# A change to a kernel

A Trainium2 kernel in Tile. Each change is traced through the code before it is run; then its result is given, and at the end why.

## The inputs

From the reference program:

~~~python
D_MODEL = 1024
BATCH = 1
SEQ = 512
DEPTH = 2
DEC_BATCH = 1
DEC_SEQ = 512
PAST_LEN = 128
N_MIXERS = 2
EXPAND = 2
D_INNER = EXPAND * D_MODEL
N_HEADS = 8
DA_HEAD_DIM = D_INNER // (2 * N_HEADS)
DA_V_DIM = 2 * DA_HEAD_DIM
DA_QK_WIDTH = 2 * N_HEADS * DA_HEAD_DIM
DA_IN = 2 * DA_QK_WIDTH + 2 * D_INNER
ROPE_THETA = 10000.0
Q_BLOCK = 128
RET_QK_DIM = D_MODEL // N_HEADS
RET_V_DIM = D_INNER // N_HEADS
RET_QK_WIDTH = N_HEADS * RET_QK_DIM
RET_IN = 2 * RET_QK_WIDTH + 2 * D_INNER
RET_CHUNK = 128
RET_ROT_BASE = 10000.0
N_ATTN_LAYERS = (DEPTH + 1) // 2
N_RET_LAYERS = DEPTH // 2
NORM_EPS = 1e-6
SUBLN_EPS = 1e-5
kernel_name = "diffattn_retnet_bidir_encoder"
_drawn_inputs = setup_inputs
def setup_inputs(seed: int = 0) -> dict:
    key = jax.random.key(seed)
    ks = jax.random.split(key, 16)
    f32 = jnp.float32
    base_decay = jnp.log(-jnp.log1p(-(2.0 ** (-5.0 - jnp.arange(N_HEADS, dtype=f32)))))
    return {
        "x_prompt": jax.random.normal(ks[0], (BATCH, SEQ, D_MODEL), f32),
        "x_sample": jax.random.normal(ks[1], (DEC_BATCH, DEC_SEQ, D_MODEL), f32),
        "norm_g": 1.0 + 0.02 * jax.random.normal(ks[2], (DEPTH, D_MODEL), f32),
        "da_w_in": jax.random.normal(ks[3], (N_ATTN_LAYERS, D_MODEL, DA_IN), f32) * D_MODEL ** -0.5,
        "da_lambda_q1": 0.1 * jax.random.normal(ks[4], (N_ATTN_LAYERS, DA_HEAD_DIM), f32),
        "da_lambda_k1": 0.1 * jax.random.normal(ks[5], (N_ATTN_LAYERS, DA_HEAD_DIM), f32),
        "da_lambda_q2": 0.1 * jax.random.normal(ks[6], (N_ATTN_LAYERS, DA_HEAD_DIM), f32),
        "da_lambda_k2": 0.1 * jax.random.normal(ks[7], (N_ATTN_LAYERS, DA_HEAD_DIM), f32),
        "da_subln_g": 1.0 + 0.02 * jax.random.normal(ks[8], (N_ATTN_LAYERS, DA_V_DIM), f32),
        "da_w_out": jax.random.normal(ks[9], (N_ATTN_LAYERS, D_INNER, D_MODEL), f32) * D_INNER ** -0.5,
        "ret_w_in": jax.random.normal(ks[10], (N_RET_LAYERS, D_MODEL, RET_IN), f32) * D_MODEL ** -0.5,
        "ret_decay_fwd": base_decay[None] + 0.1 * jax.random.normal(ks[11], (N_RET_LAYERS, N_HEADS), f32),
        "ret_decay_bwd": base_decay[None] + 0.1 * jax.random.normal(ks[12], (N_RET_LAYERS, N_HEADS), f32),
        "ret_subln_g": 1.0 + 0.02 * jax.random.normal(ks[13], (N_RET_LAYERS, RET_V_DIM), f32),
        "ret_w_out": jax.random.normal(ks[14], (N_RET_LAYERS, D_INNER, D_MODEL), f32) * D_INNER ** -0.5,
        "final_norm_g": 1.0 + 0.02 * jax.random.normal(ks[15], (D_MODEL,), f32),
    }
def setup_inputs(seed=0):
    import zlib
    import numpy as np
    out = dict(_drawn_inputs(seed))
    spreads = {}
    factors = {'da_lambda_q1': 6.61, 'da_subln_g': 5.263, 'ret_subln_g': 5.626, 'final_norm_g': 2.862}
    for name, (base, spread) in spreads.items():
        noise = np.random.default_rng([zlib.crc32(name.encode()), seed]).standard_normal(out[name].shape)
        drawn = base * np.exp(spread * noise) if base else spread * noise
        out[name] = __import__('jax').numpy.asarray(drawn.astype(out[name].dtype))
    for name, factor in factors.items():
        out[name] = (out[name] * factor).astype(out[name].dtype)
    return out
~~~

## The kernel

This version passes the check below. Lines that stand in the diff are not repeated here, as marked.

~~~python
# ... lines 1 to 3 stand in the diff
import concourse.tile as tile
from concourse import mybir
from concourse._compat import with_exitstack
F32 = mybir.dt.float32
F32R = mybir.dt.float32r
AF = mybir.ActivationFunctionType
ALU = mybir.AluOpType
AX = mybir.AxisListType
P = 128
S = 512
D = 1024
KT = D // P
NT = S // P
NH = 8
NG = 2
DI = 2048
SC = P ** -0.5
# ... lines 21 to 26 stand in the diff
    ctx: ExitStack,
    tc: tile.TileContext,
    x_prompt, x_sample, norm_g, da_w_in, lq1, lk1, lq2, lk2, da_subln_g, da_w_out,
    ret_w_in, decay_fwd, decay_bwd, ret_subln_g, ret_w_out, final_norm_g,
    rope_tab, rot_tab, ident_in, dist_in,
    y_prompt, y_sample,
):
    nc = tc.nc
    xs = (x_prompt, x_sample)
# ... lines 36 to 42 stand in the diff
        cnt[0] += 1
        return f"{s}_{cnt[0]}"
    def raw_t(shape):
        return wk.tile(shape, F32, tag="raw", name=nm("raw"), bufs=3)
    def ws_t(shape):
        return wk.tile(shape, F32R, tag="ws", name=nm("ws"), bufs=4)
    def pj_t():
        return pj.tile([P, S], F32, tag="pj", name=nm("pj"))
    def tmp_t(dt=F32):
        return wk.tile([P, S], F32, tag="sw", name=nm("sw"), bufs=1)
    def col(n=1, tag="c", bufs=2):
        return wk.tile([P, n], F32, tag=tag, name=nm(tag), bufs=bufs)
    ident = cp.tile([P, P], F32, tag="ident", name="ident")
    nc.sync.dma_start(ident, ident_in)
    rows = wk.tile([P, P], F32, tag="on", name="rows")
# ... lines 58 to 73 stand in the diff
    nc.vector.memset(mhalf, -0.5)
    gps = pj_t()
# ... lines 76 to 90 stand in the diff
            h = hh[:, k % 2, :]
# ... lines 92 to 101 stand in the diff
        m = col(n, tag=f"ms{n}")
        nc.vector.tensor_scalar(m, ss, 1.0 / D, eps, op0=ALU.mult, op1=ALU.add)
        r = col(n, tag=f"rstd{n}")
        nc.gpsimd.tensor_tensor(r, m, mhalf[:, 0:n], op=ALU.pow)
        return r
    def load_x(g):
        out = []
        for t in range(NT):
            xt = cp.tile([P, D], F32, tag=f"qk{4 * g + t}", name=nm("xnat"))
# ... lines 111 to 130 stand in the diff
            r = raw_t([P, 4, P])
            nc.sync.dma_start(
                r, w[half * 512:(half + 1) * 512, c0:c0 + P].rearrange("(k p) c -> p k c", p=P))
            s = ws_t([P, 2, 4, P])
            if deint:
                rv = r.rearrange("p k (i two) -> p k two i", two=2)
                hv = s[:, 0].rearrange("p k (two i) -> p k two i", two=2)
                lo = s[:, 1].rearrange("p k (two i) -> p k two i", two=2)
            else:
                rv, hv, lo = r, s[:, 0], s[:, 1]
            nc.scalar.copy(hv, rv)
# ... lines 142 to 148 stand in the diff
            ps = pj_t()
            for k in range(KT):
                for i, (a, b) in enumerate(PASSES):
                    nc.tensor.matmul(
                        ps, ws[k // 4][:, a, k % 4, :], hT[g][:, b, k, :],
# ... lines 154 to 177 stand in the diff
                r, w[q * 256:(q + 1) * 256, c0:c0 + 256].rearrange("(k p) c -> p k c", p=P))
# ... lines 179 to 202 stand in the diff
    def gate_steps(w, c0, e, sg):
        def ev(g, ps):
            th = junk(S)
            nc.scalar.activation(th, ps, AF.Tanh, scale=0.5)
            nc.vector.scalar_tensor_tensor(
                sg[g][:, e, :], th, 1.0, ps, op0=ALU.add, op1=ALU.mult)
        return proj_steps(w, c0 + e * P, ev)
    def run(gen):
        for _ in gen:
            pass
# ... lines 213 to 309 stand in the diff
    ls = cp.tile([P, 2], F32, tag="ls", name="ls")
    nc.vector.tensor_reduce(ls, lp, op=ALU.add, axis=AX.X)
    nc.scalar.activation(ls, ls, AF.Exp)
    neglam = cp.tile([P, 1], F32, tag="neglam", name="neglam")
    nc.vector.tensor_tensor(neglam, ls[:, 1:2], ls[:, 0:1], op=ALU.subtract)
    nc.vector.tensor_scalar(neglam, neglam, -LAMBDA_INIT, None, op0=ALU.add)
    lr = cp.tile([P, 2, NH], F32, tag="lr", name="lr")
    nc.scalar.activation(lr, dec, AF.Exp)
# ... lines 318 to 441 stand in the diff
        mid2 = wk.tile([P, P], F32, tag="on", name=nm("mid2"), bufs=2)
        nc.vector.tensor_scalar(mid, Fd[:, 384:512], 0.0, lr[:, 0, h:h + 1], op0=ALU.max, op1=ALU.mult)
        nc.vector.tensor_scalar(mid2, Fd[:, 384:512], 0.0, lr[:, 1, h:h + 1], op0=ALU.min, op1=ALU.mult)
        nc.vector.tensor_tensor(mid, mid, mid2, op=ALU.add)
# ... lines 446 to 452 stand in the diff
        aTs = {}
        for g in range(NG):
            for j in range(NT):
                s = sc.tile([P, S], F32, tag="sc", name=nm("s2"), bufs=2)
                for i, (a, b) in enumerate(PASSES):
# ... lines 458 to 465 stand in the diff
                nc.vector.tensor_tensor(aT[:, 1, :], t1, aT[:, 0, :].bitcast(F32), op=ALU.subtract)
                aTs[g, j] = aT
                step(fill[g], 2)
# ... lines 469 to 479 stand in the diff
        ons = {}
# ... lines 481 to 507 stand in the diff
_OUTS = [((1, S, D), 'float32'), ((1, S, D), 'float32')]
def _tables():
    import numpy as np
    pos = np.arange(S, dtype=np.float32)[:, None]
    def tab(inv):
        ang = (pos * inv[None, :].astype(np.float32)).astype(np.float32).astype(np.float64)
        c = np.cos(ang).astype(np.float32).T
        s = np.sin(ang).astype(np.float32).T
        return np.ascontiguousarray(np.stack([np.concatenate([c, c]), np.concatenate([s, -s])]))
    half = P // 2
    inv1 = (10000.0 ** (-np.arange(0, P, 2, dtype=np.float64) / P)).astype(np.float32)
    lin = (np.arange(half, dtype=np.float32) / np.float32(half - 1)).astype(np.float64)
    inv2 = np.float32(1.0) / (10000.0 ** lin).astype(np.float32)
    dist = np.arange(896, dtype=np.float32)[None, :] - 384.0 - np.arange(P, dtype=np.float32)[:, None]
    return [("rope", tab(inv1)), ("rot", tab(inv2)), ("ident", np.eye(P, dtype=np.float32)),
            ("dist", np.ascontiguousarray(dist.astype(np.float32)))]
def kernel(**inputs):
    import numpy as _np
    import concourse.bacc as _bacc
    import concourse.tile as _tile
    from concourse import mybir as _mybir
    from concourse.bass_utils import run_bass_kernel_spmd as _run
    nc = _bacc.Bacc("TRN2", target_bir_lowering=False, num_devices=1, dynamic_dma_scratch_size=1024)
    arrays, args = {}, []
    named = [(n, _np.ascontiguousarray(_np.asarray(inputs[n]))) for n in _INS] + _tables()
    for name, a in named:
        arrays[f"in_{name}_dram"] = a
        args.append(nc.dram_tensor(f"in_{name}_dram", a.shape, _mybir.dt.from_np(a.dtype), kind="ExternalInput").ap())
    for i, (shape, dtype) in enumerate(_OUTS):
        dt = _mybir.dt.from_np(_np.dtype(dtype))
        args.append(nc.dram_tensor(f"out_{i}_dram", shape, dt, kind="ExternalOutput").ap())
    with _tile.TileContext(nc) as tc:
        trunk_kernel(tc, *args)
    r = _run(nc, [arrays], core_ids=[0])
    got = tuple(r.results[0][f"out_{i}_dram"] for i in range(len(_OUTS)))
    return got
~~~

## The check

Each version is built for the chip and then run in the instruction-level simulator with its race detector on. The run must end, and the outputs must be finite and agree with the reference within bounds. A version can fail by a data race, a semaphore race, a deadlock, NaN or inf, wrong values, a read of memory that it has not written, or a refusal by the build. The simulator fills memory that was never written with NaN and refuses most reads of bytes that still belong to an earlier tile. Tile gives a tile its slot at its first write; tiles of one tag take their slots in the order in which the code first writes them, while other ready work may be reordered; a deadlock over slots is found when the kernel is built.

## Change 1, to the kernel above

~~~diff
--- before.py
+++ after.py
@@ -1,3 +1,4 @@
+import itertools
 import math
 from contextlib import ExitStack
 import concourse.bass as bass
@@ -21,6 +22,11 @@
 EPS = 1e-6
 SUB_EPS = 1e-5
 LAMBDA_INIT = 0.8 - 0.6 * math.exp(-0.3 * 0)
+MAN = [mybir.EngineType.PE, mybir.EngineType.DVE, mybir.EngineType.Activation]
+FILL = [(2, 2, 0, 0), (0, 2, 0, 0), (0, 1, 0, 0), (0, 2, 0, 0), (0, 1, 0, 0), (0, 2, 0, 1), (0, 1, 0, 1),
+        (0, 2, 0, 0), (2, 2, 0, 0), (4, 0, 1, 0)]
+FILL_LAST = [(0, 3, 0, 0), (0, 2, 0, 0), (0, 1, 0, 0), (0, 1, 0, 0), (0, 1, 0, 1), (0, 0, 0, 1), (0, 1, 0, 1),
+             (0, 1, 0, 1), (1, 1, 1, 0), (0, 2, 0, 0)]
 PASSES = ((0, 0), (0, 1), (1, 0))
 @with_exitstack
 def trunk_kernel(
@@ -36,7 +42,7 @@
     ys = (y_prompt, y_sample)
     cp = ctx.enter_context(tc.tile_pool(name="cp", bufs=1))
     wk = ctx.enter_context(tc.tile_pool(name="wk", bufs=2))
-    pj = ctx.enter_context(tc.tile_pool(name="pj", bufs=4, space=bass.MemoryType.PSUM))
+    pj = ctx.enter_context(tc.tile_pool(name="pj", bufs=3, space=bass.MemoryType.PSUM))
     sc = ctx.enter_context(tc.tile_pool(name="sc", bufs=1, space=bass.MemoryType.PSUM))
     cnt = [0]
     def nm(s):
@@ -58,16 +64,6 @@
     nc.scalar.dma_start(rows[0:16, :], norm_g.rearrange("l (k p) -> (l k) p", p=P))
     nc.scalar.dma_start(rows[16:18, :], da_subln_g.rearrange("l (k p) -> (l k) p", p=P))
     nc.scalar.dma_start(rows[18:20, :], ret_subln_g.rearrange("l (k p) -> (l k) p", p=P))
-    cos = cp.tile([P, S], F32, tag="cos", name="cos1")
-    sin = cp.tile([P, S], F32, tag="sin", name="sin1")
-    nc.scalar.dma_start(cos, rope_tab[0])
-    nc.scalar.dma_start(sin, rope_tab[1])
-    lv = wk.tile([P, 4, P], F32, tag="sw", name="lv", bufs=1)
-    for i, l in enumerate((lq1, lk1, lq2, lk2)):
-        nc.scalar.dma_start(lv[:, i, :], l[0:1, :].partition_broadcast(P))
-    dec = cp.tile([P, 2, NH], F32, tag="dec", name="dec")
-    nc.scalar.dma_start(dec[:, 0, :], decay_fwd[0:1, :].partition_broadcast(P))
-    nc.scalar.dma_start(dec[:, 1, :], decay_bwd[0:1, :].partition_broadcast(P))
     ones = cp.tile([P, P], F32, tag="ones", name="ones")
     nc.vector.memset(ones, 1.0)
     mhalf = cp.tile([P, NT], F32, tag="mhalf", name="mhalf")
@@ -76,15 +72,18 @@
     nc.tensor.transpose(gps[:, 0:20], rows[0:20, :], ident[0:20, 0:20])
     gcol = cp.tile([P, 20], F32, tag="gcol", name="gcol")
     nc.vector.tensor_copy(gcol[:, 0:16], gps[:, 0:16])
-    nc.vector.tensor_scalar(gcol[:, 16:18], gps[:, 16:18], 0.5 * (1.0 - LAMBDA_INIT), None, op0=ALU.mult)
-    nc.vector.tensor_scalar(gcol[:, 18:20], gps[:, 18:20], 0.5, None, op0=ALU.mult)
+    nc.vector.tensor_scalar(gcol[:, 16:18], gps[:, 16:18], 8.0 * (1.0 - LAMBDA_INIT), None, op0=ALU.mult)
+    nc.vector.tensor_scalar(gcol[:, 18:20], gps[:, 18:20], 8.0, None, op0=ALU.mult)
+    hT = {}
+    tabs = {}
     xT = [cp.tile([P, KT, S], F32, tag=f"xT{g}", name=f"xT{g}") for g in range(NG)]
     def bcast_col(R, t, c):
         dg = wk.tile([P, P], F32, tag="on", name=nm("dg"), bufs=2)
         nc.vector.tensor_scalar(dg, ident, c, None, op0=ALU.mult)
         nc.tensor.matmul(R[:, t * P:(t + 1) * P], ones, dg, start=True, stop=True)
-    def make_h(g, layer, R):
-        hT = cp.tile([P, 2, KT, S], F32R, tag=f"hT{g}", name=nm(f"hT{g}"))
+    def normalise(g, layer, R):
+        new_h(g)
+        hg = hT[g]
         for k in range(KT):
             if k % 2 == 0:
                 hh = cp.tile([P, 2, S], F32, tag=f"p{k // 2 % 2}", name=nm("h"))
@@ -92,10 +91,11 @@
             nc.vector.scalar_tensor_tensor(
                 h, xT[g][:, k, :], gcol[:, layer * KT + k:layer * KT + k + 1], R,
                 op0=ALU.mult, op1=ALU.mult)
-            nc.scalar.copy(hT[:, 0, k, :], h)
+            nc.scalar.copy(hg[:, 0, k, :], h)
             eng = nc.gpsimd if k % 2 == 0 else nc.vector
-            eng.tensor_tensor(hT[:, 1, k, :], h, hT[:, 0, k, :].bitcast(F32), op=ALU.subtract)
-        return hT
+            eng.tensor_tensor(hg[:, 1, k, :], h, hg[:, 0, k, :].bitcast(F32), op=ALU.subtract)
+    def new_R():
+        return sc.tile([P, S], F32, tag="sc", name=nm("R"), bufs=2)
     def junk(n):
         return wk.tile([P, n], F32, tag="th", name=nm("junk"), bufs=1)
     def rstd_of(ss, n, eps):
@@ -111,20 +111,27 @@
             nc.sync.dma_start(xt, xs[g][0, t * P:(t + 1) * P, :])
             out.append(xt)
         return out
-    def first_h(g, xnat):
-        R = sc.tile([P, S], F32, tag="sc", name=nm("R"), bufs=2)
-        for t in range(NT):
-            xt = xnat[t]
-            ss = col(1, tag="ssf")
-            jk = cp.tile([P, D], F32, tag="aT0", name=nm("jk"))
-            nc.scalar.activation(jk, xt, AF.Square, accum_out=ss)
-            for i in range(2):
-                ps = sc.tile([P, 4, P], F32, tag=("tp", "o")[i], name=nm("xtp"))
-                for k in range(4):
-                    nc.tensor.transpose(ps[:, k, :], xt[:, (4 * i + k) * P:(4 * i + k + 1) * P], ident)
-                nc.vector.tensor_copy(xT[g][:, 4 * i:4 * i + 4, t * P:(t + 1) * P], ps)
-            bcast_col(R, t, rstd_of(ss, 1, EPS))
-        return make_h(g, 0, R)
+    def load_tab(tab):
+        c = cp.tile([P, S], F32, tag="cos", name=nm("cos"))
+        s = cp.tile([P, S], F32, tag="sin", name=nm("sin"))
+        nc.sync.dma_start(c, tab[0])
+        nc.sync.dma_start(s, tab[1])
+        return c, s
+    def new_h(g):
+        hT[g] = cp.tile([P, 2, KT, S], F32R, tag=f"hT{g}", name=nm(f"hT{g}"))
+    def gain(layer, k):
+        return gcol[:, layer * KT + k:layer * KT + k + 1]
+    def raw_hi(g, layer, k, src):
+        nc.scalar.activation(hT[g][:, 0, k, :], src, AF.Copy, scale=gain(layer, k))
+    def raw_lo(g, layer, k, src):
+        nc.vector.scalar_tensor_tensor(
+            hT[g][:, 1, k, :], src, gain(layer, k), hT[g][:, 0, k, :].bitcast(F32),
+            op0=ALU.mult, op1=ALU.subtract)
+    def scaled_tab(g, R):
+        t = wk.tile([P, 2, S], F32, tag=f"sg{g}", name=nm("tabR"), bufs=1)
+        for i in range(2):
+            nc.vector.tensor_tensor(t[:, i, :], R, tab[i], op=ALU.mult)
+        tabs[g] = t[:, 0, :], t[:, 1, :]
     def load_cols(w, c0, deint=False):
         out = []
         for half in range(2):
@@ -142,7 +149,7 @@
             nc.gpsimd.tensor_tensor(lo, rv, hv.bitcast(F32), op=ALU.subtract)
             out.append(s)
         return out
-    def proj_steps(w, c0, evac, deint=False, piece=6, ws=None):
+    def proj_steps(w, c0, evac, deint=False, piece=3, ws=None, late=None):
         ws = ws or load_cols(w, c0, deint)
         n = 0
         for g in range(NG):
@@ -154,24 +161,30 @@
                         start=(k == 0 and i == 0), stop=(k == KT - 1 and i == 2))
                     n += 1
                     if k == KT - 1 and i == 2:
-                        evac(g, ps)
+                        if late is None:
+                            evac(g, ps)
+                        else:
+                            late[g] = lambda g=g, ps=ps: evac(g, ps)
                     if n % piece == 0:
                         yield
     def proj_T(w, c0, evac, deint=False):
         for _ in proj_steps(w, c0, evac, deint):
             pass
-    def rope(dst, ps):
+    def rope(dst, ps, scaled, g):
+        cos, sin = tabs[g]
         t2 = wk.tile([P, S], F32, tag="sw", name=nm("t2"), bufs=1)
         t1 = wk.tile([P, S], F32, tag="t1", name=nm("t1"), bufs=1)
-        nc.vector.tensor_tensor(t2[0:64, :], ps[64:128, :], sin[64:128, :], op=ALU.mult)
-        nc.vector.tensor_tensor(t2[64:128, :], ps[0:64, :], sin[0:64, :], op=ALU.mult)
-        nc.vector.tensor_tensor(t1, ps, cos, op=ALU.mult)
+        for o, p, tb in ((t2[0:64, :], ps[64:128, :], sin[64:128, :]),
+                         (t2[64:128, :], ps[0:64, :], sin[0:64, :]), (t1, ps, cos)):
+            if scaled:
+                nc.vector.scalar_tensor_tensor(o, p, SC, tb, op0=ALU.mult, op1=ALU.mult)
+            else:
+                nc.vector.tensor_tensor(o, p, tb, op=ALU.mult)
         nc.gpsimd.tensor_tensor(t1, t1, t2, op=ALU.add)
         nc.scalar.copy(dst[:, 0, :], t1)
         nc.gpsimd.tensor_tensor(dst[:, 1, :], t1, dst[:, 0, :].bitcast(F32), op=ALU.subtract)
-    def proj_v(w, c0):
-        vt = [wk.tile([P, 2, NT, 256], F32R, tag=f"v{g}", name=nm("v"), bufs=1) for g in range(NG)]
-        pss = [[pj_t() for _ in range(2)] for _ in range(NG)]
+    def v_weights(w, c0):
+        ws = []
         for q in range(4):
             r = raw_t([P, 2, 256])
             nc.sync.dma_start(
@@ -179,24 +192,25 @@
             s = ws_t([P, 2, 2, 256])
             nc.scalar.copy(s[:, 0], r)
             nc.gpsimd.tensor_tensor(s[:, 1], r, s[:, 0].bitcast(F32), op=ALU.subtract)
-            for kl in range(2):
-                k = 2 * q + kl
-                for g in range(NG):
-                    for t in range(NT):
-                        ps = pss[g][t // 2]
-                        for i, (a, b) in enumerate(PASSES):
-                            nc.tensor.matmul(
-                                ps[:, (t % 2) * 256:(t % 2) * 256 + 256],
-                                hT[g][:, b, k, t * P:(t + 1) * P], s[:, a, kl, :],
-                                start=(k == 0 and i == 0 and t % 2 == 0),
-                                stop=(k == KT - 1 and i == 2), skip_group_check=True)
-        for g in range(NG):
-            for u in range(2):
-                ps = pss[g][u].rearrange("p (t e) -> p t e", t=2)
-                nc.scalar.copy(vt[g][:, 0, 2 * u:2 * u + 2, :], ps)
-                nc.vector.tensor_tensor(
-                    vt[g][:, 1, 2 * u:2 * u + 2, :], ps,
-                    vt[g][:, 0, 2 * u:2 * u + 2, :].bitcast(F32), op=ALU.subtract)
+            ws.append(s)
+        return ws
+    def proj_v(ws, g):
+        vt = wk.tile([P, 2, NT, 256], F32R, tag=f"v{g}", name=nm("v"), bufs=1)
+        pss = [pj_t() for _ in range(2)]
+        for k in range(KT):
+            for t in range(NT):
+                for i, (a, b) in enumerate(PASSES):
+                    nc.tensor.matmul(
+                        pss[t // 2][:, (t % 2) * 256:(t % 2) * 256 + 256],
+                        hT[g][:, b, k, t * P:(t + 1) * P], ws[k // 2][:, a, k % 2, :],
+                        start=(k == 0 and i == 0 and t % 2 == 0),
+                        stop=(k == KT - 1 and i == 2), skip_group_check=True)
+        for u in range(2):
+            ps = pss[u].rearrange("p (t e) -> p t e", t=2)
+            nc.scalar.copy(vt[:, 0, 2 * u:2 * u + 2, :], ps)
+            nc.vector.tensor_tensor(
+                vt[:, 1, 2 * u:2 * u + 2, :], ps,
+                vt[:, 0, 2 * u:2 * u + 2, :].bitcast(F32), op=ALU.subtract)
         return vt
     def new_sg():
         return [wk.tile([P, 2, S], F32, tag=f"sg{g}", name=nm("sg"), bufs=1) for g in range(NG)]
@@ -213,97 +227,202 @@
     def step(gen, n=1):
         for _ in range(n):
             next(gen, None)
-    def norm_o(o, scale_col):
+    def norm_stats(o, scale_col=None):
         ss = col(tag="css")
         if scale_col is None:
-            nc.scalar.activation(junk(256), o, AF.Square, accum_out=ss)
+            nc.scalar.activation(junk(256), o[:, 0:256], AF.Square, accum_out=ss)
         else:
-            nc.scalar.activation(junk(256), o, AF.Square, scale=scale_col, accum_out=ss)
+            nc.scalar.activation(junk(256), o[:, 0:256], AF.Square, scale=scale_col, accum_out=ss)
+        nc.gpsimd.tensor_scalar(ss, ss, 256 * SUB_EPS, None, op0=ALU.add)
         rs = col(tag="crs")
-        nc.gpsimd.tensor_scalar(ss, ss, 256 * SUB_EPS, None, op0=ALU.add)
         nc.gpsimd.tensor_tensor(rs, ss, mhalf[:, 0:1], op=ALU.pow)
+        if scale_col is None:
+            return rs
         rr = col(tag="crr")
-        if scale_col is None:
-            nc.vector.tensor_scalar(rr, rs, 16.0, None, op0=ALU.mult)
-        else:
-            nc.vector.tensor_scalar(rr, rs, scale_col, 16.0, op0=ALU.mult, op1=ALU.mult)
+        nc.gpsimd.tensor_tensor(rr, rs, scale_col, op=ALU.mult)
+        return rr
+    def norm_apply(o, rr):
         on = wk.tile([P, 256], F32, tag="on", name=nm("on"), bufs=2)
-        nc.scalar.activation(on, o, AF.Copy, scale=rr)
+        nc.scalar.activation(on, o[:, 0:256], AF.Copy, scale=rr)
         return on
-    def gate_o(on, sg, oT, t):
-        tp = sc.tile([P, S], F32, tag="tp", name=nm("tpo"))
+    def turn_o(o, on):
         for e in range(2):
-            nc.tensor.transpose(tp[:, e * P:(e + 1) * P], on[:, e * P:(e + 1) * P], ident)
+            nc.tensor.transpose(o[:, 256 + e * P:256 + (e + 1) * P], on[:, e * P:(e + 1) * P], ident)
+    def gate_o(o, sg, oT, t, gc, lo_eng):
         og = wk.tile([P, 2, P], F32, tag="og", name=nm("og"), bufs=1)
-        nc.vector.tensor_tensor(
-            og, tp[:, 0:256].rearrange("p (e q) -> p e q", e=2), sg[:, :, t * P:(t + 1) * P], op=ALU.mult)
+        for e in range(2):
+            nc.vector.scalar_tensor_tensor(
+                og[:, e, :], o[:, 256 + e * P:256 + (e + 1) * P], gcol[:, gc + e:gc + e + 1],
+                sg[:, e, t * P:(t + 1) * P], op0=ALU.mult, op1=ALU.mult)
         hi = oT[:, 0, :, t * P:(t + 1) * P]
         nc.scalar.copy(hi, og)
-        nc.gpsimd.tensor_tensor(oT[:, 1, :, t * P:(t + 1) * P], og, hi.bitcast(F32), op=ALU.subtract)
+        lo_eng.tensor_tensor(oT[:, 1, :, t * P:(t + 1) * P], og, hi.bitcast(F32), op=ALU.subtract)
     def new_oT():
         return [wk.tile([P, 2, 2, S], F32R, tag=f"oT{g}", name=nm("oT"), bufs=1) for g in range(NG)]
-    def out_weights(w, h, gc, q):
+    def out_weights(w, h, q):
         r = raw_t([P, 2, 256])
         nc.sync.dma_start(
             r, w[h * 256:(h + 1) * 256, q * 256:(q + 1) * 256].rearrange("(e p) c -> p e c", p=P))
         s = ws_t([P, 2, 2, 256])
-        for e in range(2):
-            g1 = gcol[:, gc + e:gc + e + 1]
-            nc.scalar.activation(s[:, 0, e, :], r[:, e, :], AF.Copy, scale=g1)
-            nc.vector.scalar_tensor_tensor(
-                s[:, 1, e, :], r[:, e, :], g1, s[:, 0, e, :].bitcast(F32),
-                op0=ALU.mult, op1=ALU.subtract)
+        nc.scalar.copy(s[:, 0], r)
+        nc.gpsimd.tensor_tensor(s[:, 1], r, s[:, 0].bitcast(F32), op=ALU.subtract)
         return s
-    def out_unit(s, q, m, g, oT):
-        dm = 2 * q + m
+    def out_mm(s, m, oTg):
         ps = pj_t()
         n = 0
         for e in range(2):
             for a, b in PASSES:
-                nc.tensor.matmul(ps, s[:, a, e, m * P:(m + 1) * P], oT[g][:, b, e, :],
+                nc.tensor.matmul(ps, s[:, a, e, m * P:(m + 1) * P], oTg[:, b, e, :],
                                  start=(n == 0), stop=(n == 5))
                 n += 1
+        return ps
+    def add_x(g, dm, ps):
         nc.vector.tensor_tensor(xT[g][:, dm, :], ps, xT[g][:, dm, :], op=ALU.add)
-    def out_proj(w, h, gc, oT):
+    def out_proj(w, h, oT, ws):
         for q in range(4):
-            s = out_weights(w, h, gc, q)
-            for m in range(2):
-                for g in range(NG):
-                    out_unit(s, q, m, g, oT)
-    def last_out_steps(ws, wargs, g, oT, after):
-        if not ws:
-            ws.extend(out_weights(*wargs, q) for q in range(4))
+            if len(ws) <= q:
+                ws.append(out_weights(w, h, q))
+            for g in range(NG):
+                for m in range(2):
+                    add_x(g, 2 * q + m, out_mm(ws[q], m, oT[g]))
+    def last_out_steps(w, h, g, oT, ws, res, layer=None):
+        sums = []
+        def take(dm, ps):
+            add_x(g, dm, ps)
+            if layer is not None:
+                if dm == 0:
+                    new_h(g)
+                raw_hi(g, layer, dm, xT[g][:, dm, :])
+                raw_lo(g, layer, dm, xT[g][:, dm, :])
+            sq = wk.tile([P, S], F32, tag=("sw", "th")[dm % 2], name=nm("sq"), bufs=1)
+            nc.scalar.activation(sq, xT[g][:, dm, :], AF.Square)
+            if dm == 0:
+                acc = wk.tile([P, S], F32, tag="t1", name=nm("acc"), bufs=1)
+                nc.gpsimd.tensor_copy(acc, sq)
+                sums.append(acc)
+            elif dm < KT - 1:
+                nc.gpsimd.tensor_tensor(sums[0], sums[0], sq, op=ALU.add)
+            else:
+                sums.append(sq)
+        prev = None
+        for n in range(KT):
+            q, m = divmod(n, 2)
+            if len(ws) <= q:
+                ws.append(out_weights(w, h, q))
+            ps = out_mm(ws[q], m, oT[g])
+            if prev:
+                take(*prev)
+            prev = (n, ps)
+            yield
+        take(*prev)
         ssp = pj_t()
-        for q in range(4):
-            for m in range(2):
-                out_unit(ws[q], q, m, g, oT)
-                sum_sq(g, 2 * q + m, ssp)
-                yield
-        ss = ssp[:, 0:2 * NT].rearrange("p (t two) -> p t two", two=2)[:, :, 0]
-        after(g, rstd_of(ss, NT, EPS))
-    def sum_sq(g, dm, ssp):
-        sq = wk.tile([P, S], F32, tag=("sw", "t1")[dm % 2], name=nm("sq"), bufs=1)
-        nc.scalar.activation(sq, xT[g][:, dm, :], AF.Square)
-        for t in range(NT):
-            nc.tensor.matmul(ssp[:, 2 * t:2 * t + 2], sq[:, t * P:(t + 1) * P], ones[:, 0:2],
-                             start=(dm == 0 and t == 0), stop=(dm == KT - 1), skip_group_check=True)
+        for i, sq in enumerate(sums):
+            for t in range(NT):
+                nc.tensor.matmul(ssp[:, 2 * t:2 * t + 2], sq[:, t * P:(t + 1) * P], ones[:, 0:2],
+                                 start=(i == 0 and t == 0), stop=(i == 1), skip_group_check=True)
+        res[g] = rstd_of(ssp[:, 0:2 * NT].rearrange("p (t two) -> p t two", two=2)[:, :, 0], NT, EPS)
     def qk_t(i):
         return cp.tile([P, 2, S], F32R, tag=f"qk{i}", name=nm("qk"))
     w1 = da_w_in[0]
     wo1 = da_w_out[0]
-    def qk_steps(h, c, qk, ws=None):
+    def qk_steps(h, c, qk, ws=None, late=None):
         j, which = c // 2, c % 2
         def ev(g, ps):
             d = qk_t(4 * g + 2 * j + which)
             qk[g, j, which] = d
-            rope(d, ps)
-        return proj_steps(w1, which * DI + (2 * h + j) * P, ev, ws=ws)
-    xnat0 = load_x(0)
-    ws0 = load_cols(w1, 0)
-    xnat1 = load_x(1)
-    hT = [first_h(0, xnat0), first_h(1, xnat1)]
+            rope(d, ps, which == 0, g)
+        return proj_steps(w1, which * DI + (2 * h + j) * P, ev, ws=ws, late=late)
+    c0, c1 = None, None
+    xnat = {0: load_x(0)}
+    wq, wk0 = load_cols(w1, 0), load_cols(w1, DI)
+    tab = load_tab(rope_tab)
+    xnat[1] = load_x(1)
+    lv = wk.tile([P, 4, P], F32, tag="sw", name="lv", bufs=1)
+    for i, l in enumerate((lq1, lk1, lq2, lk2)):
+        nc.sync.dma_start(lv[:, i, :], l[0:1, :].partition_broadcast(P))
+    dec = cp.tile([P, 2, NH], F32, tag="dec", name="dec")
+    nc.sync.dma_start(dec[:, 0, :], decay_fwd[0:1, :].partition_broadcast(P))
+    nc.sync.dma_start(dec[:, 1, :], decay_bwd[0:1, :].partition_broadcast(P))
+    rcol = {}
+    def first_sq(g, t):
+        ss = col(1, tag="ssf", bufs=4)
+        jk = cp.tile([P, D], F32, tag="aT0", name=nm("jk"))
+        nc.scalar.activation(jk, xnat[g][t], AF.Square, accum_out=ss)
+        nc.gpsimd.tensor_scalar(ss, ss, 1.0 / D, EPS, op0=ALU.mult, op1=ALU.add)
+        r = col(1, tag="rsf", bufs=4)
+        nc.gpsimd.tensor_tensor(r, ss, mhalf[:, 0:1], op=ALU.pow)
+        rcol[g, t] = r
+    def first_T(g, k, tag, bufs):
+        pool = pj if tag == "pj" else sc
+        ps = pool.tile([P, S], F32, tag=tag, name=nm("xtp"), bufs=bufs)
+        for t in range(NT):
+            nc.tensor.transpose(ps[:, t * P:(t + 1) * P], xnat[g][t][:, k * P:(k + 1) * P], ident)
+        return ps
+    def first_R(g):
+        R = new_R()
+        for t in range(NT):
+            bcast_col(R, t, rcol[g, t])
+        return R
     qk_next = {}
-    run(qk_steps(0, 0, qk_next, ws0))
+    Rs = {}
+    BANKS = [("tp", 1), ("o", 2), ("o", 2), ("sc", 2), ("sc", 2), ("pj", 3), ("pj", 3), ("tp", 1)]
+    with tc.manual_schedule(engines=set(MAN)):
+        new_h(0)
+        lq, lk = {}, {}
+        cq = qk_steps(0, 0, qk_next, wq, lq)
+        ck = qk_steps(0, 1, qk_next, wk0, lk)
+        for t in range(3):
+            first_sq(0, t)
+        ps = {}
+        def keep(g, k, on_act):
+            (nc.scalar.copy if on_act else nc.vector.tensor_copy)(xT[g][:, k, :], ps[g, k])
+        for k in range(KT):
+            ps[0, k] = first_T(0, k, *BANKS[k])
+            raw_hi(0, 0, k, ps[0, k])
+            raw_lo(0, 0, k, ps[0, k])
+            if k == 3:
+                keep(0, 0, True)
+            if k >= 2:
+                step(cq)
+        first_sq(0, 3)
+        step(cq, 2)
+        for k in range(5, KT):
+            keep(0, k, True)
+        for k in range(1, 5):
+            keep(0, k, False)
+        step(ck, 2)
+        Rs[0] = first_R(0)
+        scaled_tab(0, Rs[0])
+        lq[0]()
+        for t in range(3):
+            first_sq(1, t)
+        step(ck, KT - 2)
+        lk[0]()
+        new_h(1)
+        for k in range(KT):
+            ps[1, k] = first_T(1, k, *BANKS[k % 3])
+            raw_hi(1, 0, k, ps[1, k])
+            raw_lo(1, 0, k, ps[1, k])
+            keep(1, k, k % 2 == 0)
+            if k >= 2:
+                step(cq)
+        first_sq(1, 3)
+        run(cq)
+        step(ck, 2)
+        Rs[1] = first_R(1)
+        scaled_tab(1, Rs[1])
+        lq[1]()
+        run(ck)
+        lk[1]()
+    rest = [qk_steps(0, c, qk_next) for c in (2, 3)]
+    for g in range(NG):
+        for c in rest:
+            step(c, KT)
+        normalise(g, 0, Rs[g])
+    for c in rest:
+        run(c)
+    for g in range(NG):
+        tabs[g] = tab
     lp = wk.tile([P, 2, P], F32, tag="on", name="lp", bufs=2)
     nc.vector.tensor_tensor(lp[:, 0, :], lv[:, 0, :], lv[:, 1, :], op=ALU.mult)
     nc.vector.tensor_tensor(lp[:, 1, :], lv[:, 2, :], lv[:, 3, :], op=ALU.mult)
@@ -318,124 +437,177 @@
     nc.vector.tensor_scalar(lr[:, 0, :], lr[:, 0, :], -1.0, None, op0=ALU.mult)
     for h in range(NH):
         qk, qk_next = qk_next, {}
-        for c in range(1, 4):
-            run(qk_steps(h, c, qk))
-        vt = proj_v(w1, 2 * DI + h * 256)
+        if h > 0:
+            for c in range(1, 4):
+                run(qk_steps(h, c, qk))
+        wv = v_weights(w1, 2 * DI + h * 256)
+        vt = [proj_v(wv, g) for g in range(NG)]
         sg = new_sg()
         run(gate_steps(w1, 3 * DI + h * 256, 0, sg))
         fill = gate_steps(w1, 3 * DI + h * 256, 1, sg)
         oT = new_oT()
         tiles = [(g, t) for g in range(NG) for t in range(NT)]
         st = [{} for _ in tiles]
-        def stage_a(i):
+        def scores(i):
             g, t = tiles[i]
-            p = cp.tile([P, 2, S], F32, tag=f"p{i % 2}", name=nm("p"))
-            sm = col(2, tag="sm")
+            st[i]['s'] = []
             for j in range(2):
                 s = sc.tile([P, S], F32, tag="sc", name=nm("sc"), bufs=2)
                 for n, (a, b) in enumerate(PASSES):
                     nc.tensor.matmul(
                         s, qk[g, j, 0][:, a, t * P:(t + 1) * P], qk[g, j, 1][:, b, :],
                         start=(n == 0), stop=(n == 2))
-                nm2 = col(tag="nm")
-                nc.vector.tensor_reduce(nm2, s, op=ALU.max, axis=AX.X, negate=True)
-                nb = col(tag="nb")
-                nc.vector.tensor_scalar(nb, nm2, SC, None, op0=ALU.mult)
-                nc.scalar.activation(p[:, j, :], s, AF.Exp, scale=SC, bias=nb, accum_out=sm[:, j:j + 1])
+                st[i]['s'].append(s)
+        def row_max(i):
+            st[i]['nm'] = []
+            for s in st[i]['s']:
+                m = col(tag="nm", bufs=4)
+                nc.vector.tensor_reduce(m, s, op=ALU.max, axis=AX.X, negate=True)
+                st[i]['nm'].append(m)
+        def exps(i):
+            p = cp.tile([P, 2, S], F32, tag=f"p{i % 2}", name=nm("p"))
+            sm = col(2, tag="sm")
+            for j in range(2):
+                nc.scalar.activation(p[:, j, :], st[i]['s'][j], AF.Exp, bias=st[i]['nm'][j],
+                                     accum_out=sm[:, j:j + 1])
+            st[i].update(p=p, sm=sm)
+        def combine(i):
+            p, sm = st[i]['p'], st[i]['sm']
             rc = col(2, tag="rc", bufs=4)
             nc.vector.reciprocal(rc, sm)
             cc = col(tag="cc")
             nc.vector.tensor_scalar(cc, sm[:, 0:1], rc[:, 1:2], neglam, op0=ALU.mult, op1=ALU.mult)
             nc.vector.scalar_tensor_tensor(p[:, 0, :], p[:, 1, :], cc, p[:, 0, :],
                                            op0=ALU.mult, op1=ALU.add)
-            st[i].update(p=p, rc=rc)
-        def stage_t(i):
+            st[i]['rc'] = rc
+        def transp(i):
             p = st[i]['p']
             tp = sc.tile([P, S], F32, tag="tp", name=nm("tpa"))
             for j in range(NT):
                 nc.tensor.transpose(tp[:, j * P:(j + 1) * P], p[:, 0, j * P:(j + 1) * P], ident)
+            st[i]['tp'] = tp
+        def a_hi(i):
             aT = cp.tile([P, 2, S], F32R, tag=f"aT{i % 2}", name=nm("aT"))
-            nc.scalar.copy(aT[:, 0, :], tp)
-            nc.vector.tensor_tensor(aT[:, 1, :], tp, aT[:, 0, :].bitcast(F32), op=ALU.subtract)
+            nc.scalar.copy(aT[:, 0, :], st[i]['tp'])
             st[i]['aT'] = aT
-        def stage_b(i):
+        def a_lo(i):
+            aT = st[i]['aT']
+            nc.vector.tensor_tensor(aT[:, 1, :], st[i]['tp'], aT[:, 0, :].bitcast(F32), op=ALU.subtract)
+        def av(i):
             g, t = tiles[i]
             aT = st[i]['aT']
-            o = sc.tile([P, 256], F32, tag="o", name=nm("o"))
+            o = sc.tile([P, S], F32, tag="o", name=nm("o"), bufs=2)
             n = 0
             for a, b in PASSES:
                 for j in range(NT):
-                    nc.tensor.matmul(o, aT[:, a, j * P:(j + 1) * P], vt[g][:, b, j, :],
+                    nc.tensor.matmul(o[:, 0:256], aT[:, a, j * P:(j + 1) * P], vt[g][:, b, j, :],
                                      start=(n == 0), stop=(n == 11))
                     n += 1
-            st[i]['on'] = norm_o(o, st[i]['rc'][:, 0:1])
-        def stage_c(i):
+            st[i]['o'] = o
+        def stats(i):
+            st[i]['rr'] = norm_stats(st[i]['o'], st[i]['rc'][:, 0:1])
+        def on_(i):
+            st[i]['on'] = norm_apply(st[i]['o'], st[i]['rr'])
+        def turn(i):
+            turn_o(st[i]['o'], st[i]['on'])
+        def gated(i):
             g, t = tiles[i]
-            gate_o(st[i]['on'], sg[g], oT[g], t)
+            gate_o(st[i]['o'], sg[g], oT[g], t, 16, nc.gpsimd)
         N = len(tiles)
         last = h == NH - 1
+        wso = []
+        rs = {}
+        step(fill, 8)
         if last:
-            wso = []
-            hT2 = []
-            def after(g, rstd):
-                R = sc.tile([P, S], F32, tag="sc", name=nm("R"), bufs=2)
-                for t in range(NT):
-                    bcast_col(R, t, rstd[:, t:t + 1])
-                hT2.append(make_h(g, 1, R))
-            fill2 = last_out_steps(wso, (wo1, h, 16), 0, oT, after)
+            fill2 = last_out_steps(wo1, h, 0, oT, wso, rs, 1)
         else:
-            fill2 = qk_steps(h + 1, 0, qk_next)
-        for i in range(N + 2):
-            if i < N:
-                stage_a(i)
-            step(fill)
-            if i >= N - 1:
-                step(fill2, 3)
-            if 0 <= i - 1 < N:
-                stage_t(i - 1)
-            if 0 <= i - 2:
-                if i == 2:
-                    step(fill, 1)
-                stage_c(i - 2)
-            if 0 <= i - 1 < N:
-                stage_b(i - 1)
-        run(fill)
-        run(fill2)
+            fill2 = qk_steps(h + 1, 0, qk_next, load_cols(w1, 2 * (h + 1) * P))
+        fills = itertools.chain(fill, fill2)
+        def at(f, i):
+            if 0 <= i < N:
+                f(i)
+        def period(i):
+            f0, f1, f2, nw = (FILL_LAST if last else FILL)[i]
+            at(scores, i)
+            at(combine, i - 1)
+            at(row_max, i)
+            step(fills, f0)
+            at(transp, i - 1)
+            at(a_hi, i - 1)
+            at(on_, i - 2)
+            at(exps, i)
+            if i <= N:
+                at(gated, i - 3)
+            at(a_lo, i - 1)
+            step(fills, f1)
+            at(av, i - 1)
+            at(stats, i - 1)
+            at(turn, i - 2)
+            if i >= N:
+                at(gated, i - 2)
+            step(fills, f2)
+            for _ in range(nw):
+                wso.append(out_weights(wo1, h, len(wso)))
+        with tc.manual_schedule(engines=set(MAN)):
+            for i in range(N if last else N + 2):
+                period(i)
         if last:
-            run(last_out_steps(wso, (wo1, h, 16), 1, oT, after))
-            hT = hT2
-        else:
-            out_proj(wo1, h, 16, oT)
+            for i in range(N, N + 2):
+                period(i)
+        run(fills)
+        if not last:
+            out_proj(wo1, h, oT, wso)
+    def R_of(rstd):
+        R = new_R()
+        for t in range(NT):
+            bcast_col(R, t, rstd[:, t:t + 1])
+        return R
+    tab = load_tab(rot_tab)
     w2 = ret_w_in[0]
     wo2 = ret_w_out[0]
-    cos = cp.tile([P, S], F32, tag="cos", name="cos2")
-    sin = cp.tile([P, S], F32, tag="sin", name="sin2")
-    nc.sync.dma_start(cos, rot_tab[0])
-    nc.sync.dma_start(sin, rot_tab[1])
     def ret_qk_steps(h, which, qk):
         def ev(g, ps):
             d = qk_t(2 * g + which)
             qk[g, which] = d
-            rope(d, ps)
+            rope(d, ps, which == 1, g)
         return proj_steps(w2, which * D + h * P, ev, deint=True)
-    fg = None
-    def finish(g, rstd):
+    out1 = last_out_steps(wo1, NH - 1, 1, oT, wso, rs, 1)
+    step(out1, 2)
+    Rs = {0: R_of(rs[0])}
+    scaled_tab(0, Rs[0])
+    run(out1)
+    qk_next = {}
+    qs, ks = ret_qk_steps(0, 0, qk_next), ret_qk_steps(0, 1, qk_next)
+    step(qs, KT)
+    Rs[1] = R_of(rs[1])
+    scaled_tab(1, Rs[1])
+    step(ks, KT)
+    normalise(0, 1, Rs[0])
+    run(qs)
+    run(ks)
+    normalise(1, 1, Rs[1])
+    for g in range(NG):
+        tabs[g] = tab
+    def finish_steps(g, rstd):
         for t in range(NT):
             y = cp.tile([P, D], F32, tag=f"qk{4 * g + t}", name=nm("y"))
             for i in range(2):
-                ps = pj_t()
+                ps = sc.tile([P, S], F32, tag=("sc", "o")[i], name=nm("yps"), bufs=2)
                 for k in range(4):
                     nc.tensor.transpose(
                         ps[:, k * P:(k + 1) * P], xT[g][:, 4 * i + k, t * P:(t + 1) * P], ident)
-                nc.vector.scalar_tensor_tensor(
-                    y[:, i * S:(i + 1) * S], ps, rstd[:, t:t + 1], fg[:, i * S:(i + 1) * S],
-                    op0=ALU.mult, op1=ALU.mult)
-            nc.sync.dma_start(ys[g][0, t * P:(t + 1) * P, :], y)
-    qk_next = {}
-    run(ret_qk_steps(0, 0, qk_next))
+                yi, fi = y[:, i * S:(i + 1) * S], fg[:, i * S:(i + 1) * S]
+                if i == 0 or t % 2 == 0:
+                    nc.vector.scalar_tensor_tensor(yi, ps, rstd[:, t:t + 1], fi, op0=ALU.mult, op1=ALU.mult)
+                else:
+                    nc.scalar.activation(yi, ps, AF.Copy, scale=rstd[:, t:t + 1])
+                    nc.gpsimd.tensor_tensor(yi, yi, fi, op=ALU.mult)
+                nc.sync.dma_start(ys[g][0, t * P:(t + 1) * P, i * S:(i + 1) * S], yi)
+            yield
     for h in range(NH):
         qk, qk_next = qk_next, {}
-        run(ret_qk_steps(h, 1, qk))
+        if h > 0:
+            run(ret_qk_steps(h, 1, qk))
         Fd = cp.tile([P, 896], F32, tag="p0", name=nm("F"))
         nc.sync.dma_start(Fd, dist_in)
         mid = wk.tile([P, P], F32, tag="og", name=nm("mid"), bufs=1)
@@ -446,7 +618,8 @@
         nc.scalar.activation(Fd[:, 0:384], Fd[:, 0:384], AF.Exp, scale=lr[:, 1, h:h + 1])
         nc.scalar.activation(Fd[:, 512:896], Fd[:, 512:896], AF.Exp, scale=lr[:, 0, h:h + 1])
         nc.scalar.activation(Fd[:, 384:512], mid, AF.Exp)
-        vt = proj_v(w2, 2 * D + h * 256)
+        wv = v_weights(w2, 2 * D + h * 256)
+        vt = [proj_v(wv, g) for g in range(NG)]
         sg = new_sg()
         oT = new_oT()
         fill = [gate_steps(w2, 2 * D + DI + h * 256, e, sg) for e in range(2)]
@@ -458,8 +631,7 @@
                     nc.tensor.matmul(s, qk[g, 1][:, a, j * P:(j + 1) * P], qk[g, 0][:, b, :],
                                      start=(i == 0), stop=(i == 2))
                 t1 = wk.tile([P, S], F32, tag="t1", name=nm("rt"), bufs=1)
-                nc.vector.scalar_tensor_tensor(
-                    t1, s, SC, Fd[:, 384 - P * j:896 - P * j], op0=ALU.mult, op1=ALU.mult)
+                nc.vector.tensor_tensor(t1, s, Fd[:, 384 - P * j:896 - P * j], op=ALU.mult)
                 tag = f"qk{4 + j}" if g == 0 else ("p1", "aT0", "aT1", "qk1")[j]
                 aT = cp.tile([P, 2, S], F32R, tag=tag, name=nm("aTr"))
                 nc.scalar.copy(aT[:, 0, :], t1)
@@ -469,11 +641,12 @@
         for f in fill:
             run(f)
         last = h == NH - 1
+        wso = []
+        rs = {}
         if last:
             fg = cp.tile([P, D], F32, tag="p0", name="fg")
             nc.sync.dma_start(fg, final_norm_g.rearrange("(a d) -> a d", a=1).partition_broadcast(P))
-            wso = []
-            fill2 = last_out_steps(wso, (wo2, h, 18), 0, oT, finish)
+            fill2 = last_out_steps(wo2, h, 0, oT, wso, rs)
         else:
             fill2 = ret_qk_steps(h + 1, 0, qk_next)
         tiles = [(g, t) for g in range(NG) for t in range(NT)]
@@ -481,27 +654,33 @@
         for i in range(len(tiles) + 2):
             if i < len(tiles):
                 g, t = tiles[i]
-                if i % 2 == 0:
-                    o = sc.tile([P, 256], F32, tag="o", name=nm("o"))
-                else:
-                    o = sc.tile([P, 256], F32, tag="sc", name=nm("o"), bufs=2)
+                o = sc.tile([P, S], F32, tag=("o", "sc")[i % 2], name=nm("o"), bufs=2)
                 n = 0
                 for a, b in PASSES:
                     for j in range(NT):
-                        nc.tensor.matmul(o, aTs[g, j][:, a, t * P:(t + 1) * P], vt[g][:, b, j, :],
+                        nc.tensor.matmul(o[:, 0:256], aTs[g, j][:, a, t * P:(t + 1) * P], vt[g][:, b, j, :],
                                          start=(n == 0), stop=(n == 11))
                         n += 1
-                ons[i] = norm_o(o, None)
+                ons[i] = o, norm_apply(o, norm_stats(o))
             if i >= 6:
                 step(fill2, 2)
             if i >= 2:
                 g, t = tiles[i - 2]
-                gate_o(ons[i - 2], sg[g], oT[g], t)
+                o, on = ons[i - 2]
+                turn_o(o, on)
+                gate_o(o, sg[g], oT[g], t, 18, nc.vector)
         run(fill2)
         if last:
-            run(last_out_steps(wso, (wo2, h, 18), 1, oT, finish))
+            out1 = last_out_steps(wo2, h, 1, oT, wso, rs)
+            step(out1, 2)
+            fin = finish_steps(0, rs[0])
+            for _ in range(KT):
+                step(out1)
+                step(fin)
+            run(out1)
+            run(finish_steps(1, rs[1]))
         else:
-            out_proj(wo2, h, 18, oT)
+            out_proj(wo2, h, oT, wso)
 _INS = ['x_prompt', 'x_sample', 'norm_g', 'da_w_in', 'da_lambda_q1', 'da_lambda_k1', 'da_lambda_q2',
         'da_lambda_k2', 'da_subln_g', 'da_w_out', 'ret_w_in', 'ret_decay_fwd', 'ret_decay_bwd',
         'ret_subln_g', 'ret_w_out', 'final_norm_g']
~~~

### Trace

1. Hunks in order.
   - Imports, `MAN`, `FILL`: new constants.
   - `pj` goes from 4 to 3 bufs.
   - The loads of cos, sin, `lv` and `dec` leave the prologue.
   - `gcol` factors 0.5 become 8.0.
   - `make_h` becomes `normalise`; `first_h` becomes `raw_hi`, `raw_lo`, `scaled_tab` (tags `sg0`, `sg1`).
   - `proj_steps` has piece 3 and `late`; `rope` takes SC and per-group tables.
   - `proj_v` is split per group (two `pj` tiles each).
   - The norm and gate functions are split, `o` widened to [P, S] with bufs 2.
   - `last_out_steps` sums squares in tags `sw`, `th`, `t1`.
   - The start runs in `tc.manual_schedule(engines=set(MAN))`, with PE, DVE and Activation.
   - Attention runs by `period(i)`; the retention head loop and `finish_steps` are reworked.

2. PSUM space. `pj` has 3 banks, `sc` 2, `o` 2, `tp` 1, which makes 8 banks of 2 KiB. `[P, S]` F32 is 2048 bytes, exactly one bank. The sum matches the 8 banks.

3. Constants. The old `rr` carried 16.0 and the weights carried 0.5·g. Now `gcol` carries 8.0 = 16·0.5, and `gate_o` applies it per value column, which lies on the partition after the transpose. Old scores used `scale=SC` in the Exp. Now q gets SC in `rope(d, ps, which == 0, g)`, and `row_max` takes the negated max of scaled scores. Retention puts SC on `which == 1` and drops it from the product with `Fd`. The algebra agrees.

4. Does raw h give the same projection? `raw_hi` writes rounded gain·x, and `raw_lo` writes gain·x minus that. The missing rstd is one factor per token, a column of ps, and `scaled_tab` multiplies R into both table halves. Rotation is linear within a token, so the factor commutes.

5. Step counts at the start. `n % 3 == 0` yields once per k, so 8 per group. Loop k = 2..7 steps `cq` six times and `step(cq, 2)` brings it to 8. At the eighth, `late[0]` is set before the yield. `lq[0]()` comes later, so the key exists. `ck` takes 2 + 6 = 8 before `lk[0]()`. For group 1, `cq` takes six and `run(cq)` the rest, then `lq[1]()`.

6. PSUM slots in the first block, with engines in written order.
   - k = 0 takes `tp`, k = 1, 2 take `o`, and the first `cq` step takes a `pj` bank.
   - k = 3, 4 take `sc`, k = 5, 6 take the other `pj` banks.
   - k = 7 wants `tp` again: `keep(0, 0, True)` at k == 3 was its last reader.
   - `step(ck, 2)` wants a fourth `pj` tile: `keep(0, 5)` on Activation precedes and needs nothing from `ck`.
   - `first_R(0)` wants `sc`: `keep(0, 3)` on DVE is already written.
   - Group 1 uses `BANKS[k % 3]`, only `tp` and `o`, so R0 may hold its `sc` slot and R1 take the other.

   No cycle over banks here.

7. SBUF slots of `qk`. `xnat[0][0]` has tag `qk0`, 4096 bytes, and `lq[0]()` writes `qk_t(0)` with the same tag and size. Readers of `xnat[0][0]` are `first_sq(0, 0)` and group 0's transposes, all earlier. `lq[1]()` writes `qk4` after group 1's transposes. These close.

8. The other one-slot tag that `rope` takes is `sw`. Who holds it when `lq[0]()` runs? Before the block stands `lv = wk.tile([P, 4, P], F32, tag="sw", name="lv", bufs=1)`, filled by four sync DMAs. `rope` has `t2 = wk.tile([P, S], F32, tag="sw", ..., bufs=1)`. The two share one slot, and `lv` is written first in code. The next tile gets the slot only when every accessor of `lv` is done. Those readers are `nc.vector.tensor_tensor(lp[:, 0, :], lv[:, 0, :], lv[:, 1, :], ...)` and its twin for rows 2 and 3, both on DVE. They stand after the `with` block, after `rest` has run as well.

9. Was that harmless in the old code? The old `lv` also held `sw` while `run(qk_steps(0, 0, qk_next, ws0))` asked for it. There the DVE was free to take ready work out of order. `lp` has tag `on`, and all `dg` tiles of both `first_h` calls, the only earlier `on` tiles, precede the first rope. So `lp` could be written, release `lv`, and rope went on. The old form closes because of that freedom.

10. Does that escape remain? Within the new block DVE keeps the written order. The first write of t2 is `o, p, tb` = t2[0:64] in `lq[0]()`, by `scalar_tensor_tensor` on DVE. Later on DVE, in the same block, comes `Rs[1] = first_R(1)`, whose `bcast_col` writes four `dg` tiles of tag `on`. Suppose even that DVE work from after the block could be hoisted into it. `lp` is an `on` tile too, and tiles of one tag are first written in code order, so `lp` must follow those four `dg` tiles.

11. The chain, closed:
    - t2 of `lq[0]()` waits for the `sw` slot, held by `lv`.
    - `lv` is released after the two `lp` multiplies.
    - `lp` must be written after the `dg` tiles of `first_R(1)`.
    - Those `dg` tiles are on DVE after t2 in the fixed order.

    So t2 waits for itself. The `on` slots do not help: bufs=2 permits two live tiles but not another order. If work after the block cannot be hoisted, the cycle is shorter still: t2 before `lp` by engine order, `lp` before t2 by slot.

12. Could another accessor arrangement free `lv`? `lv` is named only at its DMAs and in the two `lp` lines. `junk` uses `th`, rope's `t1` its own tag. No second `sw` slot exists, since both calls state bufs=1.

13. Remaining places.
    - `dec` is a cp tile with tag `dec`, read by `lr` after its DMAs.
    - `sg{g}` holds the scaled tables until ropes of c = 2, 3; `new_sg` comes later.
    - In `period`, av's o for i and turn of i-1 keep two `o` tiles; `gated(i-3)` precedes `av(i-1)`, which frees one.
    - `ones[:, 0:2]` and `gcol` scalars are written in the prologue; the gpsimd operands `ss`, `rs`, `scale_col` are SBUF.
    - `keep` reads PSUM on Activation or DVE, both legal.

    Nothing here is met before step 11.

14. Weighing: one fault, certain on every schedule, found when slots are assigned at build. Numbers and banks agree, but the build never completes. The forecast is a slot deadlock over tag `sw` between `lv` and the first rope in the manual block.

Verdict before the run: it deadlocks (chance of passing: 6 in 100).

### Result

The version deadlocked.

~~~text
DeadlockException: Deadlock detected!
Tile raw_100_531 (needed by I-532, InstDMACopy from kernel.py::139) is waiting for a slot of tag 'raw' of pool 'wk' (bufs=3); all of that tag's slots are held by raw_90_482, raw_92_487, raw_98_526.
Tile cos_2017_10762 (needed by I-10764, InstDMACopy from kernel.py::117) is waiting for a slot of tag 'cos' of pool 'cp' (bufs=1); all of that tag's slots are held by cos_14_113.
Tile sin_2018_10763 (needed by I-10765, InstDMACopy from kernel.py::118) is waiting for a slot of tag 'sin' of pool 'cp' (bufs=1); all of that tag's slots are held by sin_15_114.
Tile ws_91_484 (needed by I-485, InstTensorCopy from kernel.py::148) is waiting for a slot of tag 'ws' of pool 'wk' (bufs=4); all of that tag's slots are held by ws_11_105, ws_13_110, ws_7_95, ws_9_100.
Tile t2_50_273 (needed by I-275, InstTensorScalarPtr from kernel.py::180) is waiting for a slot of tag 'sw' of pool 'wk' (bufs=1); all of that tag's slots are held by lv_125.
Tile hT0_106_570 (needed by I-573, InstTensorCopy from kernel.py::94) is waiting for a slot of tag 'hT0' of pool 'cp' (bufs=1); all of that tag's slots are held by hT0_20_135.
Tile h_109_585 (needed by I-586, InstTensorScalarPtr from kernel.py::91) is waiting for a slot of tag 'p0' of pool 'cp' (bufs=1); all of that tag's slots are held by h_107_571.
If the tiles on a line above must be live at the same time, raise bufs= for their tag or give some of them another tag.
  line 718, in kernel: with _tile.TileContext(nc) as tc:
~~~

## Trying a fix

Steps 8 to 11 found this fault: t2_50_273, needed by I-275 at kernel.py::180, is the first rope's t2, and lv_125 holds the only `sw` slot. A repair must release `lv` before `lq[0]()`; moving its readers there needs no new slot, and the reduction also releases `lp`.

~~~diff
--- before.py
+++ after.py
@@ -394,4 +394,9 @@
         Rs[0] = first_R(0)
         scaled_tab(0, Rs[0])
+        lp = wk.tile([P, 2, P], F32, tag="on", name="lp", bufs=2)
+        nc.vector.tensor_tensor(lp[:, 0, :], lv[:, 0, :], lv[:, 1, :], op=ALU.mult)
+        nc.vector.tensor_tensor(lp[:, 1, :], lv[:, 2, :], lv[:, 3, :], op=ALU.mult)
+        ls = cp.tile([P, 2], F32, tag="ls", name="ls")
+        nc.vector.tensor_reduce(ls, lp, op=ALU.add, axis=AX.X)
         lq[0]()
         for t in range(3):
@@ -424,9 +429,4 @@
     for g in range(NG):
         tabs[g] = tab
-    lp = wk.tile([P, 2, P], F32, tag="on", name="lp", bufs=2)
-    nc.vector.tensor_tensor(lp[:, 0, :], lv[:, 0, :], lv[:, 1, :], op=ALU.mult)
-    nc.vector.tensor_tensor(lp[:, 1, :], lv[:, 2, :], lv[:, 3, :], op=ALU.mult)
-    ls = cp.tile([P, 2], F32, tag="ls", name="ls")
-    nc.vector.tensor_reduce(ls, lp, op=ALU.add, axis=AX.X)
     nc.scalar.activation(ls, ls, AF.Exp)
     neglam = cp.tile([P, 1], F32, tag="neglam", name="neglam")
~~~

On DVE both readers of `lv` now precede t2, so `sw` is free when the first rope asks. `lp` follows the four `dg` tiles of `first_R(0)` and is reduced before those of `first_R(1)`, so two `on` slots suffice and the SBUF total is unchanged. The later Exp still reads `ls`. The main risk is a second slot cycle, hidden so far, in the attention periods or the retention part; a recount of their slots found none. Chance of passing: 85 in 100.

The patched version passed the check.

The run confirms that the build now completes and the check passes; the patched version was not run on a chip. The patch cures the fault for the check and keeps the change. The first rope now follows the `lv` arithmetic in written order, which the one `sw` slot required in any case. The try's "must release `lv`" is too strong: storage for `lv` that no tile in the block asks for would also do, if SBUF has room for it.

## Why change 1 failed

`MAN` contains DVE, so `tc.manual_schedule(engines=set(MAN))` fixes its order over the block. `lv` held the only `sw` slot. Its two readers, on DVE after the block, write `lp`, whose turn under the tag `on` comes after the `dg` tiles of `first_R(1)`. In the fixed order those tiles follow t2, and t2 waits for `sw`. The slot rule comes from the check's text.

In the starting kernel no such block fixed the DVE order, and the earlier `on` tiles could finish before the first rope, so the readers of `lv` could run first.

On a chip. The build stops while the instructions are being ordered, so no program exists and nothing reaches a chip.

The trace in hindsight. The forecast was right. Steps 8 to 11 decided it.

Step 9 is false in one place. It calls the `dg` tiles "the only earlier `on` tiles". `rows = wk.tile([P, P], F32, tag="on", name="rows")` is earlier too. There are eight `dg` tiles plus `rows`; the reader of `rows` is the early transpose, so the conclusion stands.

Step 8 is false where it calls `sw` the other one-slot tag that `rope` takes: `t1` has `bufs=1` too. No tile written before the block holds `t1`, so the deadlock does not turn on it.

Step 10 left open whether DVE work after the block could be hoisted. Step 11 closed the cycle either way. By the check's slot rule the message points to hoisting: `h_107_571`, first written on DVE in `normalise` after the block, already holds the `p0` slot that `h_109_585` waits for.

The result confirms the `sw` pair. The patched version keeps the banks and step counts of steps 5 and 6, and its pass bears them out for this check.

To carry over. When a change fixes an engine's order over a block, list each tile whose last use stands in the code after a request in the block for a slot of its tag. Where the request needs that tile's slot, check that the last use can still run first. Follow the fixed order of the engines and the tags of the tiles that its readers write.
